# A change to a kernel

A Trainium2 kernel in Tile. Each change is traced through the code before it is run; then its result is given, and at the end why.

## The inputs

From the reference program:

~~~python
D_MODEL = 1024
BATCH = 1
SEQ = 256
DEPTH = 2
N_A_LAYERS = DEPTH // 2
N_B_LAYERS = DEPTH - N_A_LAYERS
MEM_TOKENS = 256
D_FF = 2816
HEAD_DIM = 64
MEM_HEADS = 4
MEM_WIDTH = MEM_HEADS * HEAD_DIM
MLSTM_HEADS = 4
MLSTM_HEAD_DIM = 192
MLSTM_WIDTH = MLSTM_HEADS * MLSTM_HEAD_DIM
MLSTM_CHUNK = 128
CONV_WIDTH = 4
DILATED_GROUPS = ((128, 1), (512, 4), (2048, 16))
HEADS_PER_GROUP = 4
N_DIL_HEADS = HEADS_PER_GROUP * len(DILATED_GROUPS)
DIL_WIDTH = N_DIL_HEADS * HEAD_DIM
A_IN_WIDTH = 4 * MLSTM_WIDTH + 2 * MLSTM_HEADS + MEM_WIDTH
B_IN_WIDTH = DIL_WIDTH + MEM_WIDTH
NUM_BUCKETS = 32
MAX_DISTANCE = 2048
RMS_EPS = 1e-6
NEG_INF = -1e30
ATTN_SCALE = HEAD_DIM ** -0.5
kernel_name = 'yoco_mlstm_dilated_macaron_hybrid'
_drawn_inputs = setup_inputs
def setup_inputs(seed: int = 0) -> dict:
    key = jax.random.key(seed)
    ks = iter(jax.random.split(key, 40))
    nrm = lambda shape, scale: jax.random.normal(next(ks), shape, jnp.float32) * scale
    gain = lambda shape: 1.0 + nrm(shape, 0.02)
    D, F = D_MODEL, D_FF
    return {
        'x': nrm((BATCH, SEQ, D), 1.0),
        'mem': nrm((BATCH, MEM_TOKENS, D), 1.0),
        'ffn1_norm': gain((DEPTH, D)),
        'ffn1_w_gate': nrm((DEPTH, D, F), D ** -0.5),
        'ffn1_w_up': nrm((DEPTH, D, F), D ** -0.5),
        'ffn1_w_down': nrm((DEPTH, F, D), F ** -0.5),
        'ffn2_norm': gain((DEPTH, D)),
        'ffn2_w_gate': nrm((DEPTH, D, F), D ** -0.5),
        'ffn2_w_up': nrm((DEPTH, D, F), D ** -0.5),
        'ffn2_w_down': nrm((DEPTH, F, D), F ** -0.5),
        'mix_norm': gain((DEPTH, D)),
        'mem_norm': gain((DEPTH, D)),
        'w_mem_kv': nrm((DEPTH, D, 2 * MEM_WIDTH), D ** -0.5),
        'mem_q_norm': gain((DEPTH, HEAD_DIM)),
        'mem_k_norm': gain((DEPTH, HEAD_DIM)),
        'a_w_in': nrm((N_A_LAYERS, D, A_IN_WIDTH), D ** -0.5),
        'a_conv': nrm((N_A_LAYERS, CONV_WIDTH, 2 * MLSTM_WIDTH), CONV_WIDTH ** -0.5),
        'a_gate_bias': jnp.concatenate([nrm((N_A_LAYERS, MLSTM_HEADS), 0.1),
                                        3.0 + nrm((N_A_LAYERS, MLSTM_HEADS), 0.5)], axis=-1),
        'a_h_norm': gain((N_A_LAYERS, MLSTM_HEADS, MLSTM_HEAD_DIM)),
        'a_w_out': nrm((N_A_LAYERS, MLSTM_WIDTH + MEM_WIDTH, D), (MLSTM_WIDTH + MEM_WIDTH) ** -0.5),
        'b_w_q': nrm((N_B_LAYERS, D, B_IN_WIDTH), D ** -0.5),
        'b_q_norm': gain((N_B_LAYERS, HEAD_DIM)),
        'b_w_out': nrm((N_B_LAYERS, DIL_WIDTH + MEM_WIDTH, D), (DIL_WIDTH + MEM_WIDTH) ** -0.5),
        'kv_norm': gain((D,)),
        'w_kv': nrm((D, 2 * DIL_WIDTH), D ** -0.5),
        'kv_k_norm': gain((HEAD_DIM,)),
        'rel_bias': nrm((NUM_BUCKETS, N_DIL_HEADS), 0.3),
    }
def setup_inputs(seed=0):
    import zlib
    import numpy as np
    out = dict(_drawn_inputs(seed))
    spreads = {}
    factors = {'ffn1_norm': 4.447,
     'ffn2_norm': 5.416,
     'mix_norm': 3.933,
     'mem_norm': 8.0,
     'mem_q_norm': 8.0,
     'mem_k_norm': 8.0,
     'a_h_norm': 6.461,
     'b_q_norm': 8.0,
     'kv_norm': 8.0,
     'kv_k_norm': 8.0,
     'rel_bias': 2.822}
    for name, (base, spread) in spreads.items():
        noise = np.random.default_rng([zlib.crc32(name.encode()), seed]).standard_normal(out[name].shape)
        drawn = base * np.exp(spread * noise) if base else spread * noise
        out[name] = __import__('jax').numpy.asarray(drawn.astype(out[name].dtype))
    for name, factor in factors.items():
        out[name] = (out[name] * factor).astype(out[name].dtype)
    return out
~~~

## The kernel

This version passes the check below. Parts that the changes do not touch are left out, as marked.

~~~python
from contextlib import ExitStack
import numpy as np
import concourse.bass as bass
import concourse.tile as tile
from concourse import mybir
F32 = mybir.dt.float32
F32R = mybir.dt.float32r
BF16 = mybir.dt.bfloat16
AF = mybir.ActivationFunctionType
ALU = mybir.AluOpType
AX = mybir.AxisListType
PSUM = bass.MemoryType.PSUM
DRAM = bass.MemoryType.DRAM
P = 128
D = 1024
NK = D // P
# ... lines 17 to 24 left out
RING = 8
RAW = 6
AHEAD = 3
SLACK = 0.8
LATER = 1.5
EARLY = 0.0
WARM = 9
def turned(layer, which, b):
    return b < NB - 1 and ((layer, which) != (0, 1) or b > 1)
MEMORY = {(0, 1, 4): 0, (1, 1, 4): 1}
TAIL = 3
A_ORDER = (6, 7, 0, 1, 2, 3, 4, 5)
B_ORDER = (0, 2, 4, 6, 7, 1, 3, 5)
def _stream():
    units = []
    def proj(key, name, index, cols, each):
        k = 0
        while k < NK:
            n = min(each, NK - k)
            width = n * sum(b - a for _, a, b in cols)
            units.append((key + (k,), (name, index, cols, k, n), width))
# ... lines 46 to 51 left out
    def memory(layer):
        for m in range(2):
            units.append((("memT", layer, m), ("memT", None, None, m, 1), D))
        single(("mkv", layer), "w_mem_kv", layer, 0, 512, 2)
    def ffn(layer, which):
        g, u, d = (f"ffn{which}_w_{s}" for s in ("gate", "up", "down"))
        def gu(b):
            lo, hi = b * FB, (b + 1) * FB
            proj(("gu", layer, which, b), None, layer, ((g, lo, hi), (u, lo, hi)), 2)
        def dn(b):
            for c in range(2):
                rows = "turned" if turned(layer, which, b) else None
                units.append((("dn", layer, which, b, c), (d, layer, rows, 2 * b + c, 1), D))
# ... lines 65 to 74 stand in the diff
    ffn(0, 1)
    single(("a", "gq"), "a_gq", None, 0, 264, 3)
    for key, lo in (("q0", 0), ("k0", MW), ("v0", 2 * MW),
                    ("q1", 384), ("k1", MW + 384), ("v1", 2 * MW + 384),
# ... lines 79 to 81 left out
    ffn(0, 2)
    for b in range(3):
        single(("kv", b), "w_kv", None, b * 512, (b + 1) * 512, 2)
    ffn(1, 1)
# ... lines 86 to 90 left out
def _pack(units, w):
    parts = []
    for _, src, _ in units:
# ... lines 94 to 102 left out
        for cname, lo, hi in cols:
            a = w[cname][index] if index is not None else w[cname]
            pieces.append(a[k * P:(k + n) * P, lo:hi].reshape(n, P, hi - lo))
        parts.append(np.concatenate(pieces, axis=2).transpose(1, 0, 2).reshape(-1))
    return np.concatenate(parts)
def _bucket(dist):
    max_exact = 16
    d_f = np.maximum(dist, 1).astype(np.float32)
    large = max_exact + (np.log(d_f / np.float32(max_exact)) / np.float32(np.log(2048 / max_exact))
                         * np.float32(16)).astype(np.int32)
    large = np.minimum(large, 31)
    return np.where(dist < max_exact, dist, large)
def _consts():
# ... lines 116 to 124 stand in the diff
    mask = np.zeros((P, 384), np.float32)
# ... lines 126 to 132 stand in the diff
    a[-1] = [-step, n]
    return bass.AP(ap.tensor, ap.offset + (n - 1) * step, a)
class _Model:
    COST = {"scalar": (0.03, 0.9e-3), "vector": (0.07, 1.04e-3), "gpsimd": (0.24, 0.8e-3)}
# ... lines 137 to 146 left out
        self.banks = set()
        self.table = None
        self.latest = 0.0
        self.window, self.columns, self.fast = 0, 0.0, False
# ... lines 151 to 153 left out
        lo = ap.offset % a[0][0] if a[0][0] else ap.offset
        hi = lo + 1
# ... lines 156 to 161 left out
    def ready(self, ap, write=False, engine=None):
        name, lo, hi = self.span(ap)
# ... lines 164 to 167 left out
    def lag(self, before, engine, written=True):
# ... lines 169 to 172 left out
        name, lo, hi = self.span(ap)
# ... lines 174 to 178 left out
    def tile(self, key, bufs, t, bank=False):
        held = self.slots.setdefault(key, [])
        base = 0.0
        if len(held) >= bufs:
            old = held.pop(0)
            b, marks = self.marks.pop(old, (0.0, ()))
            base = max([b] + [m[2] + 0.2 for m in marks])
        held.append(t.tensor.name)
        if bank:
            self.banks.add(t.tensor.name)
        self.marks[t.tensor.name] = (base, [])
    def free(self, key, bufs):
        held = self.slots.get(key, [])
# ... lines 192 to 197 left out
        at = max([self.ready(a, False, "tensor") for a in ins] +
                 [self.ready(a, True, "tensor") for a in outs] + [self.clock["tensor"]])
# ... lines 200 to 205 left out
    def run(self, engine, cost, outs, ins, delay=0.0):
        at = max([self.ready(a, False, engine) for a in ins] +
                 [self.ready(a, True, engine) for a in outs] + [0.0])
# ... lines 209 to 219 left out
        self.model, self.name, self.engine = model, name, engine
# ... lines 221 to 255 left out
        self.model, self.pool, self.bufs, self.bank = model, pool, bufs, bank
    def tile(self, shape, dtype, tag=None, bufs=None, name=None):
        kw = {k: v for k, v in (("tag", tag), ("bufs", bufs)) if v is not None}
        t = self.pool.tile(shape, dtype, name=name, **kw)
        self.model.tile((id(self), tag or name), bufs or self.bufs, t[:], self.bank)
        return t
# ... lines 262 to 270 left out
class _Kernel:
    def __init__(self, tc, ctx, io, out, units):
        self.model = _Model()
        self.tc, self.nc, self.io, self.out = tc, _Engines(self.model, tc.nc), io, out
# ... lines 275 to 277 left out
        self.offset = []
        off = 0
        for _, src, width in units:
            self.offset.append(off)
            off += P * width
        self.tiles = {}
# ... lines 284 to 291 left out
        self.bank = 0
        self.holder = [None, None]
        def pool(name, bufs=1, **kw):
            return self.pool(ctx, name, bufs, **kw)
        self.const = pool("const")
        self.keep = pool("keep")
        self.rawp = pool("raw", RAW)
        self.ring = pool("ring", RING)
        self.work = pool("work", 2)
        self.small = pool("small", 8)
        self.mm = pool("mm", 2, space=PSUM)
        self.tp = pool("tp", 2, space=PSUM)
        self.acc = pool("acc", 4, space=PSUM)
        self.dram = pool("dram", space=DRAM)
        self.banks = {"tp": self.tp, "acc": self.acc}
        self.held = {"tp": 0, "acc": 0}
    def pool(self, ctx, name, bufs=1, **kw):
# ... lines 309 to 313 left out
    def spawn(self, steps):
        c = _Chain(steps, self.now)
        self.side.append(c)
        return c
# ... lines 318 to 347 left out
    def finish(self, *chains):
        for c in chains:
            while c is not None and not c.done:
                e = self.earliest() if not self.nested else c
                self.step(c if c.ready <= e.ready else e)
    def wait(self, *chains):
        for c in chains:
            while not c.done:
                self.model.latest = max(self.model.latest, c.ready + 0.01)
                yield
    def when(self, *aps):
        self.model.latest = max([self.model.latest] + [self.model.ready(a) for a in aps])
        yield
    def psum(self, pool, shape, name):
        p, waited = self.banks[pool], 0.0
        while True:
            if self.held[pool] >= p.bufs:
                yield 0.05
                continue
            t = self.model.free((id(p), pool), p.bufs) - EARLY
            if t <= max(self.now, waited):
                break
            waited = t
            self.model.latest = max(self.model.latest, t)
            yield
        self.held[pool] += 1
        return p.tile(shape, F32, tag=pool, name=name)
    def leave(self, pool):
        self.held[pool] -= 1
    def load_unit(self):
        i, self.loaded = self.loaded, self.loaded + 1
        width = self.units[i][2]
        raw = self.rawp.tile([P, 1024], F32, tag="raw", name=f"raw{i}")
        o = self.offset[i]
        src = self.io["wts"][o:o + P * width].rearrange("(p w) -> p w", p=P)
        for s in self.parts(i):
            self.nc.sync.dma_start(raw[:, s], src[:, s])
        self.raw[i] = raw
    def parts(self, i):
        n = self.units[i][2]
        return [slice(0, n // 2), slice(n // 2, n)] if i == 0 else [slice(0, n)]
    def emit_unit(self):
        i, self.next = self.next, self.next + 1
        key, _, width = self.units[i]
        hi = self.ring.tile([P, 1024], F32R, tag="hi", name=f"hi{i}")
        lo = self.ring.tile([P, 1024], F32R, tag="lo", name=f"lo{i}")
# ... lines 394 to 411 left out
        self.tiles[i] = (hi, lo, c)
# ... lines 413 to 426 left out
        at = max(model.ready(self.raw[i][:, :self.units[i][2]]),
                 model.free((id(self.ring), "hi"), RING), model.free((id(self.ring), "lo"), RING))
# ... lines 429 to 436 left out
        hi, lo, chain = self.tiles[i]
# ... lines 438 to 446 left out
    def matmul(self, out, lhsT, rhs, start, stop):
        self.pe.matmul(out, lhsT=lhsT, rhs=rhs, start=start, stop=stop)
        n = out.free_size()
        columns = n if lhsT.dtype == F32R else 4 * n
        self.model.product(columns, max(columns, 4 * lhsT.free_size()) if columns > n else n,
                           lhsT.partition_size(), [out], [lhsT, rhs])
    def transpose(self, out, in_, ident):
        self.pe.transpose(out, in_, ident)
        self.model.product(2 * P, 2 * P, P, [out], [in_])
# ... lines 456 to 465 left out
    def rpow(self, ss, n, scale):
# ... lines 467 to 469 left out
        nc.gpsimd.tensor_scalar(e[:, :n], ss, scale, EPS, ALU.mult, ALU.add)
        nc.gpsimd.tensor_tensor(r[:, :n], e[:, :n], self.mhalf[:, :n], ALU.pow)
        return r
    def rms(self, src, out, later=LATER):
        nc = self.nc
        yield from self.when(src)
        yield later
        ss = self.small.tile([P, 2], F32, tag="ss", name="ss")
        for h in range(2):
            junk = self.work.tile([P, 512], BF16, tag="junk", name="junk")
            nc.scalar.activation(junk, src[:, h * 512:(h + 1) * 512], AF.Square, scale=1.0 / 32.0,
                                 accum_out=ss[:, h:h + 1])
# ... lines 482 to 492 stand in the diff
            yield from self.split(hi[:, s, :], lo[:, s, :], ps[:, :len(chunks), :])
            self.leave("tp")
            return
        for j, c in enumerate(chunks):
            nc.scalar.activation(hi[:, c, :], ps[:, j, :], AF.Copy, scale=gain[:, c:c + 1])
            if j == 0:
                yield
        for j, c in enumerate(chunks):
# ... lines 501 to 512 stand in the diff
            yield from self.wait(self.normed[t][0])
# ... lines 514 to 524 stand in the diff
        return after
    def head_norm(self, src, n, out, rstd):
        nc = self.nc
        sq = self.work.tile([P, 512], F32, tag="sq", name="sq")
        nc.scalar.activation(sq[:, :n * 64], src, AF.Square, scale=rstd)
        nc.vector.tensor_scalar(out, src, rstd, None, ALU.mult)
        yield FREE
        ss = self.small.tile([P, 8], F32, tag="hss", name="hss")
        nc.vector.tensor_reduce(ss[:, :n], sq[:, :n * 64].rearrange("p (h e) -> p h e", e=64),
                                AX.X, ALU.add)
# ... lines 535 to 552 left out
            mt = self.work.tile([P, D], F32, tag="mem", name="mt")
# ... lines 554 to 579 left out
        self.bank = 1 - b
        ps = self.bank_of(b, str(key[0]))
# ... lines 582 to 585 left out
    def opening(self, ps, key):
        nc = self.nc
        self.xT = [self.xt_tiles(t) for t in range(2)]
        gain = self.gains[0]
# ... lines 590 to 630 left out
    def ffn(self, layer, which, after, memory=None):
        with ExitStack() as ctx:
            self.ffn_in(layer, which, after, memory, self.pool(ctx, f"ffn{layer}{which}"))
    def ffn_in(self, layer, which, after, memory, fp):
        nc = self.nc
        acc, chains, hT, blocks, made = [], {}, {}, {}, {}
        def activated(ps, t, out):
            yield from self.wait(self.stats[t])
            rstd = self.rstd[t]
            sil = self.work.tile([P, FB], F32, tag="ta", bufs=4, name="sil")
# ... lines 641 to 646 left out
                h = self.work.tile([P, FB], F32, tag="ta", bufs=4, name="h")
# ... lines 648 to 660 left out
                h = self.work.tile([P, FB], F32, tag="ta", bufs=4, name="h")
# ... lines 662 to 667 left out
        def placed(b, before):
            yield from self.wait(*before)
# ... lines 670 to 691 left out
        def dn(b, t):
            if len(acc) == t:
                self.freed_bank(*[made[t, i] for i in range(2)])
                acc.append([self.acc.tile([P, 512], F32, tag="acc", name=f"acc{t}{h}")
                            for h in range(2)])
            self.finish(chains.pop((b, t)))
            parts = hT.pop((b, t))
            last = b == NB - 1
            pairs = [(c, h) for h in range(2) for c in range(2)] if last else \
                    [(c, h) for c in range(2) for h in range(2)]
            for n, (c, h) in enumerate(pairs):
                wh, wl = self.get("dn", layer, which, b, c)
                self.until(max(self.model.ready(a) for a in (wl, parts[c][1])))
                f = slice(h * 512, (h + 1) * 512)
                self.mm3(acc[t][h], parts[c], (wh[:, f], wl[:, f]),
                         b == 0 and c == 0, last and c == 1)
                if last and n % 2:
                    nc.vector.scalar_tensor_tensor(self.x[t][:, f], acc[t][h], 0.5, self.x[t][:, f],
                                                   ALU.mult, ALU.add)
                    after(t, h)
                if h == 1:
                    self.release("dn", layer, which, b, c)
                self.tick()
        for b in range(NB - 1):
            if (layer, which, b) == (0, 1, 0):
                ps = [self.acc.tile([P, 512], F32, tag="acc", name="gups") for _ in range(2)]
                self.opening(ps, ("gu", 0, 1, 0))
                for t in range(2):
                    follow(0, t, self.spawn(hidden(0, t)(ps[t])))
                continue
            if (layer, which, b) == (0, 1, 1):
                ps = [self.acc.tile([P, 512], F32, tag="acc", name="gups") for _ in range(2)]
                self.both(ps, ("gu", 0, 1, 1))
                for t in range(2):
                    follow(1, t, self.spawn(hidden(1, t)(ps[t])))
# ... lines 727 to 737 stand in the diff
        dn(NB - 2, 0)
        dn(NB - 1, 0)
        for b in range(NB - 3, NB):
            dn(b, 1)
    def memory_kv(self, layer, pool):
# ... lines 743 to 745 left out
        mk = self.mk[layer]
        chains = []
        def keys(m):
            def steps(ps):
                kn = self.work.tile([P, 512], F32, tag="kn", name="kn")
                yield from self.wait(self.mem_stats[m])
# ... lines 752 to 761 left out
        ps, xT = [], []
        for k in range(0, NK, 2):
            for m in range(2):
# ... lines 765 to 771 left out
                for j in range(2):
                    s = slice(j * 512, (j + 1) * 512)
                    self.mm3(ps[m], (hi[:, k + j, :], lo[:, k + j, :]), (wh[:, s], wl[:, s]),
                             k + j == 0, k + j == NK - 1)
                self.release("mkv", layer, k)
                if k + 2 == NK:
                    self.release("memT", layer, m)
                    self.holder[m] = self.spawn(keys(m)(ps[m]))
                    chains.append(self.holder[m])
                self.tick()
        return kmT, vm, chains
    def memory_attn(self, qT, rq, mem, dst):
        nc = self.nc
        kmT, vm, chains = mem
# ... lines 786 to 798 stand in the diff
            yield
            both = self.work.tile([P, 2, 512], F32, tag="mem", name="mp")
            p = both[:, 0, :].rearrange("p (c m) -> p c m", c=2)
            pT = both[:, 1, :].rearrange("p (b t) -> p b t", b=4)
            den = self.small.tile([P, 2], F32, tag="den", name="den")
            for c in range(2):
                nc.scalar.activation(p[:, c, :], ps[:, c, :], AF.Exp, bias=nm[:, c:c + 1],
                                     scale=rq[:, j, c:c + 1], accum_out=den[:, c:c + 1])
            self.leave("acc")
            yield
# ... lines 809 to 814 stand in the diff
                    self.transpose(tp[:, 2 * c + m, :], p[:, c, m * P:(m + 1) * P], self.ident)
# ... lines 816 to 822 stand in the diff
            for m in range(2):
# ... lines 824 to 830 stand in the diff
    def out_part(self, key, t, acc, haT, order, chunks, after=None):
        nc = self.nc
        last = chunks[-1] == order[-1]
        pairs = [(c, h) for c in chunks for h in range(2)]
        if last:
            pairs = pairs[:-2 * TAIL] + [(c, h) for h in range(2) for c in chunks[-TAIL:]]
        for c, h in pairs:
            wh, wl = self.get(key, c)
            self.until(max(self.model.ready(a) for a in (wl, haT[c][1])))
            f = slice(h * 512, (h + 1) * 512)
            self.mm3(acc[h], haT[c], (wh[:, f], wl[:, f]),
# ... lines 842 to 850 left out
    def mixer_a(self, after):
        nc, io = self.nc, self.io
        with ExitStack() as ctx:
            mp = self.pool(ctx, "ma")
# ... lines 855 to 861 left out
            nc.sync.dma_start(hgain, bass.AP(hg.tensor, hg.offset, [[0, P], [1, MW]]))
            mq, mem = self.mq[0], self.mem
            vx = mp.tile([P, 2, 4, DK + 1], F32, name="vx")
            nc.gpsimd.memset(vx[:, :, :, DK:DK + 1], 1.0)
            qT = [mp.tile([P, 3, 256], F32, name=f"qT{i}") for i in range(2)]
            kT = [mp.tile([P, 3, 256], F32, name=f"kT{i}") for i in range(2)]
            qmT = [mp.tile([P, 2, P], F32, name=f"qmT{t}") for t in range(2)]
            rq = [mp.tile([P, 4], F32, name=f"rqa{t}") for t in range(2)]
            haM = [[mp.tile([P, 2, P], F32R, name=f"ham{t}{i}") for i in range(2)]
                   for t in range(2)]
            g = mp.tile([P, 2, 8], F32, name="g")
            ab = mp.tile([P, 2, 4], F32, name="ab")
# ... lines 874 to 879 stand in the diff
            def query(t):
                def steps(ps):
                    yield from self.wait(self.stats[t])
                    rstd = self.rstd[t]
                    nc.vector.scalar_tensor_tensor(g[:, t, :], ps[:, 256:264], rstd, gbias,
                                                   ALU.mult, ALU.add)
                    qn = self.work.tile([P, 512], F32, tag="kn", name="qn")
                    yield from self.query_rms(ps[:, :256], 4, qn[:, :256], rq[t], rstd)
                    yield
                    tp = yield from self.psum("tp", [P, 4, P], "tpq")
                    for c in range(2):
                        self.transpose(tp[:, c, :], qn[:, c * P:(c + 1) * P], self.ident)
# ... lines 892 to 895 left out
            def gates():
# ... lines 897 to 901 left out
                nc.scalar.activation(ab, ab, AF.Ln, bias=1.0)
                yield
                nc.vector.tensor_tensor(nlf, nlf, ab, ALU.add)
                yield
                pu = yield from self.psum("acc", [P, 512], "pu")
                self.matmul(pu[0:4, 0:P], nlf[:, 0, :], self.tri, True, False)
                self.matmul(pu[0:4, 0:P], g[:, 0, 0:4], self.ident, False, True)
                self.matmul(pu[0:4, P:2 * P], nlf[:, 0, :], self.ones, True, False)
                self.matmul(pu[0:4, P:2 * P], nlf[:, 1, :], self.tri, False, False)
                self.matmul(pu[0:4, P:2 * P], g[:, 1, 0:4], self.ident, False, True)
                nc.vector.tensor_copy(uT, pu[0:4, :256])
# ... lines 913 to 918 stand in the diff
                    for a, o in ((uT, 0), (ncg, 4)):
                        self.transpose(tpu[:, 8 * t + o:8 * t + o + 4], a[:, t * P:(t + 1) * P],
                                       self.ident[0:4, 0:4])
                nc.vector.tensor_copy(uc, tpu[:, :16].rearrange("p (t c) -> p t c", t=2))
                self.leave("tp")
                nc.vector.tensor_tensor(em, uc[:, :, 0:4], g[:, :, 0:4], ALU.subtract)
                nc.vector.tensor_tensor(em, em, uc[:, :, 4:8], ALU.add)
                yield
                nc.scalar.activation(em, em, AF.Exp)
            def conv(pre, base, dst):
                yield from self.when(*pre)
# ... lines 930 to 945 left out
            def qk(name, base, dst, between=lambda t: None):
                pre = []
                def copy(t):
                    def steps(ps):
                        pr = self.work.tile([P, 384], F32, tag="ta", bufs=4, name="pre")
                        nc.scalar.activation(pr, ps[:, :384], AF.Copy, scale=self.rstd[t])
                        pre.append(pr)
                        yield
                    return steps
# ... lines 955 to 958 left out
                return self.spawn(conv(pre, base, dst))
            def vproj(pair):
                def copy(t):
                    def steps(ps):
                        nc.scalar.activation(vx[:, t, 2 * pair:2 * pair + 2, 0:DK],
                                             ps[:, :384].rearrange("p (h e) -> p h e", h=2),
                                             AF.Copy, scale=self.rstd[t])
                        yield
                    return steps
                for t in range(2):
                    c = self.block(t, ("a", f"v{pair}"), 384, 2, copy(t))
# ... lines 970 to 984 stand in the diff
                    nc.gpsimd.affine_select(e[:, s], e[:, s], pattern=[[1, P]],
                                            compare_op=ALU.is_ge, fill=0.0, base=0,
                                            channel_multiplier=-1)
                yield
                yield from self.wait(*wait)
                yield from self.when(kT[pair], qT[pair], e)
                ps = yield from self.psum("acc", [P, 512], "sc")
                parts = ((0, slice(0, P)), (1, slice(0, 64))) if j == 0 else \
                        ((1, slice(64, P)), (2, slice(0, P)))
                for cols, s, t in ((slice(0, 256), slice(0, P), slice(0, 256)),
                                   (slice(256, 384), slice(P, 256), slice(P, 256))):
# ... lines 996 to 1009 left out
                den = self.small.tile([P, 2], F32, tag="dn", name="dn")
# ... lines 1011 to 1031 left out
            def heads(pair, wait):
                return [self.spawn(head(2 * pair + j, wait)) for j in range(2)]
            def oproj(pair, wait, ts):
                def gated(t):
                    def steps(ps):
                        sg = self.work.tile([P, 384], F32, tag="ta", bufs=4, name="sg")
                        nc.scalar.activation(sg, ps[:, :384], AF.Sigmoid, scale=self.rstd[t])
                        yield from self.wait(*wait)
# ... lines 1040 to 1044 left out
            def turned(t, parts):
                for chunks, waits in parts:
                    yield from self.wait(*waits)
# ... lines 1048 to 1051 left out
            def remember(t):
                yield from self.wait(*memory_chains[:t])
# ... lines 1054 to 1059 left out
            waits = [qk("q0", 0, qT[0], first_block), qk("k0", 6, kT[0])]
# ... lines 1061 to 1065 left out
            waits = [qk("q1", 3, qT[1]), qk("k1", 9, kT[1])]
# ... lines 1067 to 1072 left out
            for t in range(2):
                gated1 = oproj(1, chains1, [t])[0]
                tiles = self.xt_tiles(t)
# ... lines 1076 to 1080 left out
            acc = [[self.acc.tile([P, 512], F32, tag="acc", name=f"oacc{t}{h}") for h in range(2)]
# ... lines 1082 to 1085 left out
            for t in range(2):
                self.finish(rest[t])
                self.out_part("ao", t, acc[t], haT[t], A_ORDER, A_ORDER[5:], after)
    def shared_kv(self, again):
        nc, io = self.nc, self.io
        kp = self.shared
        self.kT = kp.tile([P, 6, 256], F32, name="kTs")
        self.v = kp.tile([P, 2, MW], F32, name="vs")
        self.bias = kp.tile([P, 12, 256], F32, name="bias")
        rel = kp.tile([32, 12], F32, name="rel")
        kg = self.kg
# ... lines 1097 to 1105 stand in the diff
            rr = self.work.tile([12, 384], F32, tag="ta", bufs=4, name="rr")
            nc.vector.tensor_tensor(rr, pb[0:12, :384], mask, ALU.add)
            self.leave("tp")
            diag = self.dram.tile([12, 384], F32, name="diag")
            nc.sync.dma_start(diag, rr)
            nc.sync.dma_start(self.bias,
                              bass.AP(diag.tensor, diag.offset, [[1, P], [384, 12], [1, 256]]))
        def taken(b, t):
            nk = (8, 4, 0)[b]
            def steps(ps):
                yield from self.wait(self.stats[t])
# ... lines 1117 to 1138 left out
    def mixer_b(self, after):
        nc, io = self.nc, self.io
        with ExitStack() as ctx:
            mp = self.pool(ctx, "mb")
            qg, mq = self.qg, self.mq[1]
            qT = [mp.tile([P, NK, P], F32, name=f"qTb{t}") for t in range(2)]
            rq = [mp.tile([P, 16], F32, name=f"rqb{t}") for t in range(2)]
            haT = [None, None]
            def query(b, t):
                def steps(ps):
                    qn = self.work.tile([P, 512], F32, tag="kn", name="qn")
                    yield from self.wait(self.stats[t])
                    rstd = self.rstd[t]
                    yield from self.query_rms(ps, 8, qn, rq[t][:, 8 * b:8 * b + 8], rstd)
                    yield
                    tp = yield from self.psum("tp", [P, 4, P], "tpq")
                    for c in range(4):
                        self.transpose(tp[:, c, :], qn[:, c * P:(c + 1) * P], self.ident)
                    if b == 0:
                        nc.scalar.activation(qT[t][:, 0:4, :], tp, AF.Copy, scale=qg)
                    else:
                        nc.scalar.activation(qT[t][:, 4:6, :], tp[:, 0:2, :], AF.Copy, scale=qg)
# ... lines 1161 to 1193 stand in the diff
                den = self.small.tile([P, 1], F32, tag="denb", name="denb")
                nc.scalar.activation(s, s, AF.Exp, bias=nm, accum_out=den)
                yield
                nc.vector.reciprocal(den, den)
                nc.vector.tensor_scalar(s, s, den, None, ALU.mult)
                yield
                blocks = [(g, i) for g in range(3) for i in range(ns)]
                for lo in range(0, len(blocks), 3):
                    tp = yield from self.psum("tp", [P, 4, P], "tpp")
                    for q, (g, i) in enumerate(blocks[lo:lo + 3]):
                        self.transpose(tp[:, q, :], s[:, g, i * P:(i + 1) * P], self.ident)
                    yield
                    pt = self.work.tile([P, 3, P], F32, tag=("hh", "hl")[j % 2], bufs=5, name="pTb")
                    nc.scalar.copy(pt, tp[:, :3, :])
                    self.leave("tp")
                    pT += [pt[:, q, :] for q in range(3)]
            def values(t, p, lanes, pT, before):
                yield from self.wait(*lanes, *before)
                yield from self.when(pT[0][-1], pT[1][-1])
                ns = t + 1
                po = yield from self.psum("acc", [P, 4, P], "po")
                for g in range(3):
                    for i in range(ns):
                        for j in range(2):
                            h = 4 * g + 2 * p + j
                            self.matmul(po[j * 64:(j + 1) * 64, g, :],
                                        self.v[:, i, h * 64:(h + 1) * 64], pT[j][g * ns + i],
                                        i == 0, i == ns - 1)
                yield
                yield from self.split(*(a[:, p:p + 5:2, :] for a in haT[t]), po[:, :3, :])
                self.leave("acc")
            def remember(t, queries, before):
                yield from self.wait(*queries, *before)
                yield from self.memory_attn([qT[t][:, 6 + c, :] for c in range(2)],
                                            rq[t][:, 12:16], self.mem,
                                            lambda: [a[:, 6:8, :] for a in haT[t]])
            lanes, pairs, memory = [[], []], [[], []], [None, None]
            def attention(t):
# ... lines 1232 to 1243 stand in the diff
                chunks = [tuple(a[:, c, :] for a in haT[t]) for c in range(NK)]
                acc = [pool.tile([P, 512], F32, tag=tag, name=f"oacc{t}{h}") for h in range(2)]
                self.finish(pairs[t][0])
                self.out_part("bo", t, acc, chunks, B_ORDER, B_ORDER[:3])
                self.finish(memory[t])
                self.out_part("bo", t, acc, chunks, B_ORDER, B_ORDER[3:5])
                self.finish(pairs[t][1])
                self.out_part("bo", t, acc, chunks, B_ORDER, B_ORDER[5:], after)
# ... lines 1252 to 1254 left out
            out(0, self.mm, "mm")
            out(1, self.mm, "mm")
    def run(self, stop=None):
        nc, io = self.nc, self.io
# ... lines 1259 to 1265 stand in the diff
        nc.vector.memset(warm, 0.0)
        ps = self.tp.tile([P, 512], F32, tag="tp", name="warm")
        for _ in range(WARM):
            self.pe.matmul(ps, lhsT=warm[:, :P], rhs=warm, start=True, stop=True)
        g = self.const.tile([P, 78], F32, name="gains")
        self.gains = [g[:, i * NK:(i + 1) * NK] for i in range(9)]
        heads = [g[:, 72 + i:73 + i] for i in range(6)]
        self.mk, self.mq, self.kg, self.qg = heads[0:2], heads[2:4], heads[4], heads[5]
        self.xraw = [self.work.tile([P, 4, 2 * P], F32, tag="mem", name="xraw") for _ in range(2)]
        def load_xT(q):
            nc.sync.dma_start(self.xraw[q // 2][:, 2 * (q % 2):2 * (q % 2) + 2, :], io["xT"][q])
        def load_x(t):
            self.x.append(self.keep.tile([P, D], F32, name=f"x{t}"))
            nc.sync.dma_start(self.x[t], io["x"][0, t * P:(t + 1) * P, :])
            self.rstd[t] = self.keep.tile([P, 1], F32, tag=f"rstd{t}", bufs=2, name="rstd")
        nc.scalar.dma_start(g, io["gains"])
        table = self.const.tile([P, 1], F32, name="table")
# ... lines 1283 to 1286 left out
        self.load_unit()
        c = self.const.tile([P, 384], F32, name="consts")
        self.ident, self.tri, self.ones = (c[:, i * P:(i + 1) * P] for i in range(3))
        load_x(0)
# ... lines 1291 to 1298 stand in the diff
        then = self.then
        def memory(layer, pool):
            if layer == 0:
                self.memory_stats()
            self.mem = self.memory_kv(layer, pool)
        with ExitStack() as ctx:
            pool = self.pool(ctx, "memory")
            self.ffn(0, 1, store if stop == 1 else then(1), lambda: memory(0, pool))
            if stop == 1:
                return
            self.mixer_a(store if stop == 2 else then(2))
        if stop == 2:
# ... lines 1311 to 1317 stand in the diff
            self.ffn(1, 1, store if stop == 4 else then(5), lambda: memory(1, self.shared))
            if stop == 4:
                return
            self.mixer_b(store if stop == 5 else then(6))
        if stop == 5:
            return
        self.ffn(1, 2, store)
_PLAIN = ["x", "mem", "a_gate_bias", "a_h_norm", "rel_bias"]
def _arrays(inputs):
    w = {k: np.asarray(v) for k, v in inputs.items()}
# ... lines 1328 to 1345 left out
def _program(tc, units, io, out, stop=None):
# ... lines 1347 to 1349 left out
def kernel(**inputs):
# ... lines 1351 to 1354 left out
    io = {k: nc.dram_tensor(f"in_{k}", a.shape, mybir.dt.from_np(a.dtype), kind="ExternalInput").ap()
# ... lines 1356 to 1361 left out
~~~

## The check

Each version is built for the chip and then run in the instruction-level simulator with its race detector on. The run must end, and the outputs must be finite and agree with the reference within bounds. A version can fail by a data race, a semaphore race, a deadlock, NaN or inf, wrong values, a read of memory that it has not written, or a refusal by the build. The simulator fills memory that was never written with NaN and refuses most reads of bytes that still belong to an earlier tile. Tile gives a tile its slot at its first write; tiles of one tag take their slots in the order in which the code first writes them, while other ready work may be reordered; a deadlock over slots is found when the kernel is built. The race detector takes semaphore waits and drains, with what follows from them, as order. Queue order serves between TensorE's matmuls and transposes, except in the row-tile case below; on another engine it does not order a compute instruction's write after an earlier compute instruction's read, whatever the distance. It also counts as data races, when nothing orders them, two engines on one PSUM bank and 32-partition quadrant, reads included; two matmuls from different row tiles of one tiling mode into one bank and quadrant; and two Pool instructions in which different Q7 cores both read or both write the same 16 partitions, the cores being counted from each operand's start partition. A wait on an engine's compute instruction covers its earlier compute instructions. Most reads of SBUF or PSUM bytes last written under another tensor's name are refused, padding included.

## Change 1, to the kernel above

~~~diff
--- before.py
+++ after.py
@@ -65,10 +65,10 @@
         gu(0)
         for b in range(1, NB - 1):
             gu(b)
+            if b > 1:
+                dn(b - 2)
             if (layer, which, b) in MEMORY:
                 memory(MEMORY[layer, which, b])
-            if b > 1:
-                dn(b - 2)
         gu(NB - 1)
         for b in range(NB - 3, NB):
             dn(b)
@@ -116,9 +116,6 @@
     ident = np.eye(P, dtype=np.float32)
     tri = np.triu(np.ones((P, P), np.float32))
     ones = np.ones((P, P), np.float32)
-    sel = np.zeros((P, 4, P), np.float32)
-    for h in range(4):
-        sel[h, h] = 1.0
     d = np.arange(384) - 127
     hot = np.zeros((P, 384), np.float32)
     hot[_bucket(np.maximum(d, 0)), np.arange(384)] = 1.0
@@ -126,7 +123,7 @@
     for h in range(12):
         window, dil = GROUPS[h // 4]
         mask[h] = np.where((d >= 0) & (d <= window) & (d % dil == 0), 0.0, NEG)
-    return np.concatenate([ident, tri, ones, sel.reshape(P, 512), hot, mask], axis=1)
+    return np.concatenate([ident, tri, ones, hot, mask], axis=1)
 def _rev(ap):
     a = [list(e) for e in ap.ap]
     step, n = a[-1]
@@ -482,11 +479,14 @@
         yield
         nc.gpsimd.tensor_scalar(out, ss[:, 0:1], ss[:, 1:2], EPS, ALU.add, ALU.add)
         nc.gpsimd.tensor_tensor(out, out, self.mhalf[:, 0:1], ALU.pow)
-    def transposed(self, src, hi, lo, chunks, gain=None):
+    def transposed(self, src, hi, lo, chunks, gain=None, kept=None, old=False):
         nc = self.nc
-        ps = yield from self.psum("tp", [P, 4, P], "tps")
-        for j, c in enumerate(chunks):
-            self.transpose(ps[:, j, :], src[:, c * P:(c + 1) * P], self.ident)
+        if old:
+            ps = kept[:, chunks[0]:chunks[-1] + 1, :]
+        else:
+            ps = yield from self.psum("tp", [P, 4, P], "tps")
+            for j, c in enumerate(chunks):
+                self.transpose(ps[:, j, :], src[:, c * P:(c + 1) * P], self.ident)
         yield
         if gain is None:
             s = slice(chunks[0], chunks[-1] + 1)
@@ -501,12 +501,15 @@
             g = gain[:, c:c + 1]
             nc.vector.scalar_tensor_tensor(lo[:, c, :], ps[:, j, :], g, hi[:, c, :].bitcast(F32),
                                            ALU.mult, ALU.subtract)
-        self.leave("tp")
+        if kept is not None and not old:
+            nc.scalar.copy(kept[:, chunks[0]:chunks[-1] + 1, :], ps)
+        if not old:
+            self.leave("tp")
     def xt_tiles(self, t):
         hi = self.keep.tile([P, NK, P], F32R, tag=f"xh{t}", name=f"xh{t}")
         lo = self.keep.tile([P, NK, P], F32R, tag=f"xl{t}", name=f"xl{t}")
         return hi, lo
-    def norm(self, t, h, gain, later):
+    def norm(self, t, h, gain, later, keep, old):
         if h == 0:
             self.xT[t] = self.xt_tiles(t)
         else:
@@ -514,11 +517,14 @@
         yield from self.when(self.x[t][:, h * 512:(h + 1) * 512])
         if later:
             yield later
-        yield from self.transposed(self.x[t], *self.xT[t], [4 * h + j for j in range(4)], gain)
-    def then(self, gain, old=False, later=0.0):
+        if keep and h == 0:
+            self.kept[t] = self.work.tile([P, NK, P], F32, tag="mem", name="xr")
+        yield from self.transposed(self.x[t], *self.xT[t], [4 * h + j for j in range(4)], gain,
+                                   self.kept[t] if keep or old else None, old)
+    def then(self, gain, old=False, keep=False, later=0.0):
         def after(t, h):
             self.normed[t] = self.normed[t][:1] if h else []
-            self.normed[t].append(self.spawn(self.norm(t, h, self.gains[gain], t * later)))
+            self.normed[t].append(self.spawn(self.norm(t, h, self.gains[gain], t * later, keep, old)))
             if h and not old:
                 self.rstd[t] = self.keep.tile([P, 1], F32, tag=f"rstd{t}", bufs=2, name="rstd")
                 self.stats[t] = self.spawn(self.rms(self.x[t], self.rstd[t], LATER + later))
@@ -727,11 +733,11 @@
             else:
                 for t in range(2):
                     gu(b, t)
-            if (layer, which, b) in MEMORY:
-                memory()
             if 1 < b < NB - 1:
                 for t in range(2):
                     dn(b - 2, t)
+                    if t == 0 and (layer, which, b) in MEMORY:
+                        memory()
         gu(NB - 1, 0)
         dn(NB - 3, 0)
         gu(NB - 1, 1)
@@ -786,13 +792,15 @@
         yield from self.wait(*chains)
         yield from self.when(kmT, vm, *qT)
         rq = rq.rearrange("p (c j) -> p j c", j=2)
-        turned = []
+        scores, turned = [], []
         for j in range(2):
-            r = slice(j * 64, (j + 1) * 64)
-            ps = yield from self.psum("acc", [P, 2, 256], "ms")
-            for c in range(2):
+            scores.append((yield from self.psum("acc", [P, 2, 256], "ms")))
+        for c in range(2):
+            for j, ps in enumerate(scores):
+                r = slice(j * 64, (j + 1) * 64)
                 self.matmul(ps[:, c, :], qT[c][r, :], kmT[r, c, :], True, True)
-            yield
+        yield
+        for j, ps in enumerate(scores):
             nm = self.small.tile([P, 2], F32, tag="nm", name="nm")
             nc.vector.tensor_reduce(nm, ps, AX.X, ALU.max, negate=True)
             nc.vector.tensor_tensor(nm, nm, rq[:, j, :], ALU.mult)
@@ -809,6 +817,8 @@
             nc.vector.reciprocal(den, den)
             nc.vector.tensor_tensor(p, p, den.unsqueeze(2).to_broadcast([P, 2, 256]), ALU.mult)
             yield
+            turned.append((p, pT))
+        for p, pT in turned:
             tp = yield from self.psum("tp", [P, 4, P], "tpp")
             for c in range(2):
                 for m in range(2):
@@ -816,7 +826,6 @@
             yield
             nc.scalar.copy(pT, tp)
             self.leave("tp")
-            turned.append(pT)
             yield
         po = yield from self.psum("acc", [P, 4, P], "po")
         for c in range(2):
@@ -824,7 +833,7 @@
                 for j in range(2):
                     h = 2 * c + j
                     self.matmul(po[j * 64:(j + 1) * 64, c, :], vm[:, m, h * 64:(h + 1) * 64],
-                                turned[j][:, 2 * c + m, :], m == 0, m == 1)
+                                turned[j][1][:, 2 * c + m, :], m == 0, m == 1)
         yield
         yield from self.split(*dst(), po[:, :2, :])
         self.leave("acc")
@@ -874,6 +883,7 @@
             nlf = mp.tile([P, 2, 4], F32, name="nlf")
             uT = mp.tile([4, 256], F32, name="uT")
             ncg = mp.tile([4, 256], F32, name="ncg")
+            ncb = mp.tile([P, 4, 256], F32, name="ncb")
             uc = mp.tile([P, 2, 8], F32, name="uc")
             em = mp.tile([P, 2, 4], F32, name="em")
             ha = [mp.tile([P, MW], F32, name=f"ha{t}") for t in range(2)]
@@ -913,6 +923,9 @@
                 self.leave("acc")
                 nc.vector.tensor_tensor_scan(ncg, uT, uT, 0.0, ALU.max, ALU.max)
                 nc.vector.tensor_scalar(ncg, ncg, -1.0, None, ALU.mult)
+                spread = self.dram.tile([4, 256], F32, name="spread")
+                nc.sync.dma_start(spread, ncg)
+                nc.sync.dma_start(ncb, bass.AP(spread.tensor, spread.offset, [[0, P], [256, 4], [1, 256]]))
                 yield
                 tpu = yield from self.psum("tp", [P, 512], "tpu")
                 for t in range(2):
@@ -970,15 +983,12 @@
                 self.finish(c)
             def head(h, wait):
                 pair, j = divmod(h, 2)
-                yield from self.when(uc, ncg)
-                pe = yield from self.psum("acc", [P, 512], "pe")
-                self.matmul(pe[:, :256], self.sel[0:4, h * P:(h + 1) * P], ncg, True, True)
+                yield from self.when(uc, ncb)
                 e = self.work.tile([P, 384], F32, tag="hh", bufs=5, name="e")
-                nc.vector.tensor_scalar(e[:, 0:256], pe[:, 0:256], uc[:, 0, h:h + 1], 0.0,
+                nc.vector.tensor_scalar(e[:, 0:256], ncb[:, h, :], uc[:, 0, h:h + 1], 0.0,
                                         ALU.add, ALU.min)
-                nc.vector.tensor_scalar(e[:, 256:384], pe[:, P:256], uc[:, 1, h:h + 1], 0.0,
+                nc.vector.tensor_scalar(e[:, 256:384], ncb[:, h, P:256], uc[:, 1, h:h + 1], 0.0,
                                         ALU.add, ALU.min)
-                self.leave("acc")
                 yield
                 nc.scalar.activation(e, e, AF.Exp)
                 for s in (slice(0, P), slice(256, 384)):
@@ -1097,9 +1107,9 @@
         def biases():
             nc.sync.dma_start(rel, io["rel_bias"])
             hot = self.work.tile([32, 384], F32, tag="ta", bufs=4, name="hot")
-            nc.sync.dma_start(hot, io["consts"][0:32, 896:1280])
+            nc.sync.dma_start(hot, io["consts"][0:32, 384:768])
             mask = self.work.tile([12, 384], F32, tag="ta", bufs=4, name="mask")
-            nc.sync.dma_start(mask, io["consts"][0:12, 1280:1664])
+            nc.sync.dma_start(mask, io["consts"][0:12, 768:1152])
             yield 8.0
             pb = yield from self.psum("tp", [P, 512], "pb")
             self.matmul(pb[0:12, :384], rel, hot, True, True)
@@ -1161,33 +1171,43 @@
                         nc.scalar.activation(qT[t][:, 6:8, :], tp[:, 2:4, :], AF.Copy, scale=mq)
                     self.leave("tp")
                 return steps
-            def attend(t, j, queries, before, pT):
+            def score(t, p, queries, before, out):
                 yield from self.wait(*queries, *before)
                 yield from self.when(qT[t], rq[t])
+                n = (t + 1) * P
+                lanes = range(2 * p, 2 * p + 2)
+                if t == 0:
+                    banks = []
+                    for _ in lanes:
+                        banks.append((yield from self.psum("acc", [P, 4, P], "pa")))
+                    ps = [[bank[:, g, :] for g in range(3)] for bank in banks]
+                    tiles = [self.work.tile([P, 3, P], F32, tag="ta", bufs=4, name="s")
+                             for _ in lanes]
+                else:
+                    banks = []
+                    for _ in range(3):
+                        banks.append((yield from self.psum("acc", [P, 2, 256], "pa")))
+                    ps = [[banks[j][:, 0, :], banks[j][:, 1, :], banks[2][:, j, :]] for j in range(2)]
+                    tiles = [mp.tile([P, 3, 256], F32, tag="s", bufs=2, name="s") for _ in lanes]
+                for g in range(3):
+                    for i, j in enumerate(lanes):
+                        h = 4 * g + j
+                        r = slice((h % 2) * 64, (h % 2) * 64 + 64)
+                        self.matmul(ps[i][g], qT[t][r, h // 2, :], self.kT[r, h // 2, :n], True, True)
+                yield
+                for i, j in enumerate(lanes):
+                    for g in range(3):
+                        h = 4 * g + j
+                        nc.vector.scalar_tensor_tensor(tiles[i][:, g, :], ps[i][g],
+                                                       rq[t][:, h:h + 1], _rev(self.bias[:, h, :n]),
+                                                       ALU.mult, ALU.add)
+                for _ in banks:
+                    self.leave("acc")
+                out.extend(tiles)
+            def attend(t, j, scored, tiles, pT):
+                yield from self.wait(scored)
                 ns = t + 1
-                n = ns * P
-                if t == 0:
-                    s = self.work.tile([P, 3, P], F32, tag="ta", bufs=4, name="s")
-                    pa = yield from self.psum("acc", [P, 4, P], "pa")
-                    ps = [pa[:, g, :] for g in range(3)]
-                else:
-                    s = mp.tile([P, 3, 256], F32, tag="s", bufs=2, name="s")
-                    pa = yield from self.psum("acc", [P, 2, 256], "pa")
-                    pb = yield from self.psum("acc", [P, 2, 256], "pb")
-                    ps = [pa[:, 0, :], pa[:, 1, :], pb[:, 0, :]]
-                for g in range(3):
-                    h = 4 * g + j
-                    r = slice((h % 2) * 64, (h % 2) * 64 + 64)
-                    self.matmul(ps[g], qT[t][r, h // 2, :], self.kT[r, h // 2, :n], True, True)
-                yield
-                for g in range(3):
-                    h = 4 * g + j
-                    nc.vector.scalar_tensor_tensor(s[:, g, :], ps[g], rq[t][:, h:h + 1],
-                                                   _rev(self.bias[:, h, :n]),
-                                                   ALU.mult, ALU.add)
-                self.leave("acc")
-                if t:
-                    self.leave("acc")
+                s = tiles[j % 2]
                 nm = self.small.tile([P, 1], F32, tag="nmb", name="nmb")
                 nc.vector.tensor_reduce(nm, s, AX.XY, ALU.max, negate=True)
                 yield
@@ -1232,12 +1252,12 @@
                 queries = [self.block(t, ("bq", b), 512, 2, query(b, t)) for b in range(2)]
                 haT[t] = self.xt_tiles(t)
                 for p in range(2):
-                    pT = [[], []]
+                    pT, tiles = [[], []], []
+                    before = lanes[0][2 * p:2 * p + 2] + pairs[0][p:p + 1] if t else []
+                    before += lanes[t][:2] if t and p else []
+                    scored = self.spawn(score(t, p, queries, before, tiles))
                     for j in range(2):
-                        before = [lanes[t - 1][2 * p + j]] if t else []
-                        before += lanes[t][j:j + 1] if t and p else []
-                        before += pairs[0][p:p + 1] if t else []
-                        lanes[t].append(self.spawn(attend(t, 2 * p + j, queries, before, pT[j])))
+                        lanes[t].append(self.spawn(attend(t, 2 * p + j, scored, tiles, pT[j])))
                     pairs[t].append(self.spawn(values(t, p, lanes[t][2 * p:], pT, [])))
                 memory[t] = self.spawn(remember(t, queries, memory[:t]))
             def out(t, pool, tag):
@@ -1259,7 +1279,7 @@
         self.x, self.xT = [], [None, None]
         self.rstd, self.stats, self.normed = [None, None], [None, None], [[], []]
         self.mem_rstd = [self.keep.tile([P, 1], F32, name=f"memr{m}") for m in range(2)]
-        self.mem_stats = [None, None]
+        self.mem_stats, self.kept = [None, None], [None, None]
         self.mhalf = self.const.tile([P, 16], F32, name="mhalf")
         nc.gpsimd.memset(self.mhalf, -0.5)
         warm = self.const.tile([P, 512], BF16, name="warm")
@@ -1291,8 +1311,6 @@
         self.load_unit()
         load_x(1)
         nc.sync.dma_start(c, io["consts"][:, 0:3 * P])
-        self.sel = self.const.tile([4, 512], F32, name="sel")
-        nc.sync.dma_start(self.sel, io["consts"][0:4, 384:896])
         def store(t, h):
             f = slice(h * 512, (h + 1) * 512)
             nc.sync.dma_start(self.out[0, t * P:(t + 1) * P, f], self.x[t][:, f])
@@ -1311,7 +1329,7 @@
             return
         with ExitStack() as ctx:
             self.shared = self.pool(ctx, "shared")
-            self.ffn(0, 2, store if stop == 3 else then(3))
+            self.ffn(0, 2, store if stop == 3 else then(3, keep=True))
             if stop == 3:
                 return
             self.shared_kv(then(4, True))
~~~

### Trace

1. Hunks in order.
- `_stream`: `dn(b - 2)` units now precede the `memory` units at b = 4.
- `_consts`: `sel` dropped; `hot` and `mask` move down 512 columns.
- `transposed`, `norm`, `then`: new `keep`/`old` path; tile `xr` [P, 8, 128] F32, pool `work`, tag "mem"; a ScalarE copy out of the "tp" bank.
- `ffn_in`: `memory()` moves between `dn(b - 2, 0)` and `dn(b - 2, 1)`.
- `memory_attn`: both "acc" score banks taken first; transposes moved after both softmaxes.
- `mixer_a`: `ncb` [P, 4, 256], DRAM tile `spread`, two DMAs; the `pe` matmul and its bank go.
- `biases`: new `consts` offsets.
- `mixer_b`: `score` split from `attend`; "acc" banks 2 or 3 per pair; tags "ta", "s".
- `run`: `self.kept`, `self.sel` load removed, `then(3, keep=True)`.

2. Constants. ident, tri, ones fill 0:384, `hot` 384:768, `mask` 768:1152. The loads read `0:32, 384:768` and `0:12, 768:1152`, which agree. `self.sel` had one printed reader, the removed matmul.

3. Stream order against use. At (0, 1, 4) the stream is gu(4), dn(2, c0), dn(2, c1), memT 0, memT 1, mkv k = 0, 2, 4, 6. Use is gu(4, t0), gu(4, t1), dn(2, t0), memory, dn(2, t1). From group to group (gu, dn, memory), first uses follow the stream. Does `RING = 8` hold them? The dn units stay live until dn(2, t1), the memT units until `k + 2 == NK`. That is 2 + 2, plus 4 mkv at most: 8 slots, and each mkv is released per k. The gu(4) units have had both uses. The bodies of `get` and `release` are left out.

4. The kept path. `then(4, True)` in the passing code already set `old`, but only to skip `rms`. Now `norm` passes `old` on, and `ps = kept[:, chunks[0]:chunks[-1] + 1, :]`. Writers: norm(t, 0) copies chunks 0:4, norm(t, 1) waits on `self.normed[t][0]` and copies 4:8 into the same `xr`. All 8 chunks are written under that name, ungained, as the reader needs. The source is [P, 4, P], the destination matches. VectorE and ScalarE both read the "tp" bank; the Trainium skill, PSUM — Partial Sum Buffer, counts two readers on one bank and quadrant as a collision. Both are reads of one tile `tps`, and Tile serializes same-bank pairs of two engines within a tensor. `leave("tp")` is skipped exactly when no bank was taken.

5. Tag "mem" while `xr` lives. Two slots of 4096 bytes; `xr` is 8 × 128 × 4 = 4096, so nothing grows. Both slots are held from the end of ffn(0, 2) to the `again` calls in `shared_kv`. The other users are `xraw` (opening), `mt` (layer 0 only) and `mp` (the mixers). The printed tiles that `shared_kv` takes from `work` use "ta". Does the reader follow the writer in trace order? The old norm at h = 0 waits only on `x[t]`. The lines of `shared_kv` that call `again`, and its kv blocks that consume gain-3 `xT`, are left out; `xt_tiles(t)` has one slot per tag, so the old norm's hi write follows those blocks' reads.

6. `memory_attn` banks. Two "acc" banks are held, one `leave("acc")` per j remains. Matmul j = 0 reads partitions 0:64, j = 1 reads 64:128: two row tiles, now alternating, each into its own tile `scores[j]`, so its own bank. Two `mp` tiles, p0 and p1, fill both "mem" slots until the `po` matmuls; pT is the other half of the same tile, so no third slot is needed. `remember` waits on the earlier memory chain. `turned[j][1]` is pT.

7. `ncb`. `spread` receives all of `ncg` after the negation. The pattern [[0, P], [256, 4], [1, 256]] repeats the source only and ends at element 1023 of 1024. `ncb[p, h, :] = ncg[h, :]`, what `sel` picked. The pattern is built on `spread.tensor`, so Tile sees the read after the write. The new operands are SBUF fp32 with a pointer scalar on partition 0. The removed `psum` and `leave` go together. Growth is 4 KiB in "ma", less 2 KiB for `sel`; the total cannot be formed.

8. `score`, t = 0. p = 0: lanes 0, 1; h = 4g + j, so h % 2 = j % 2. Lane i = 0 reads partitions 0:64 into `banks[0]`, lane 1 reads 64:128 into `banks[1]`. One row tile per bank. p = 1 is the same with lanes 2, 3. Four "ta" tiles can be live in 4 slots, first written in lane order, each freed by its `attend`.

9. `score`, t = 1. `ps = [[banks[j][:, 0, :], banks[j][:, 1, :], banks[2][:, j, :]] ...]`. With p = 0:
- g = 0: h = 0 (rows 0:64) to bank 0; h = 1 (rows 64:128) to bank 1.
- g = 1: h = 4 to bank 0; h = 5 to bank 1.
- g = 2: h = 8, rows 0:64, to `banks[2][:, 0, :]`; h = 9, rows 64:128, to `banks[2][:, 1, :]`.

[P, 2, 256] F32 is 2048 bytes, one bank. Both outputs span 128 partitions, so all four quadrants. The last two matmuls have K = 64, M = 128, the same tiling mode, different row tiles, and are issued back to back. Does a wait separate them? They write disjoint columns and no `yield` or other engine lies between. h = 8 and h = 9 both read `qT[1][:, 4, :]` and `kT[:, 4, :]`, written by the same instructions, so h = 9 brings no wait that could follow from h = 8. Tile gives two TensorE instructions queue order only. The Trainium skill, PSUM — Partial Sum Buffer, states that different row tiles cannot use one bank at once and that software must synchronise them. The old `attend` gave each lane its own `pa` and `pb`. The pair is unordered; p = 1 repeats it with h = 10 and 11.

10. Values and slots in `score`. Each matmul has start and stop, so clearing the bank's bits leaves the earlier data. Tag "s" has 2 slots, and p = 1 waits on `lanes[t][:2]`. Could chains stall in `psum`, each holding part of 4 "acc" banks? score(1, 0) needs 3 and a memory chain 2; with 2 and 1 held, one more is free for either, and the memory chain then leaves. Holdings of 2, 1 and 1 with a `po` clear when `values` leaves. Tiles taken by `self.acc.tile` directly are not counted in `held`; two such accumulator tiles are live in ffn when `memory()` now runs, but `memory_kv`'s bank lines are left out, and `holder` points at the mm banks.

11. Weighing. Constants, ring, kept path, `ncb` and memory attention close on printed lines or rest on lines left out. A slot deadlock at build is possible with the larger "acc" holdings, yet no cycle was shown. The two row tiles writing `banks[2]` in score at t = 1 meet on every schedule. The build should succeed and the detector should report that bank conflict in `mixer_b`.

Verdict before the run: it fails with a data race (chance of passing: 7 in 100).

### Result

The version failed with a data race.

~~~text
PsumBankConflict: PSUM bank conflict (core 0): PE WRITE(pa_7064) and the earlier PE WRITE(pa_7064) both use PSUM bank 6, partitions 0-31, and nothing orders them: the earlier instruction is PE instruction #3548 and engine PE is only synchronized with PE instructions through #3536. PSUM collision: two Tensor Engine matmuls from different row tiles (stationary operands at SBUF partitions 0 and 64, tiling mode 64x128) write the same PSUM bank quadrant (partitions 0-127 and 0-127) without ordering. The PE array runs different row tiles of one tiling mode concurrently; on trn2 this is NRT error 1004 (PSUM_COLLISION) at 4 or more fp32 columns per matmul and silently wrong sums at 1-2 columns.
Prior Instruction I-7071 :  PE Matmult wait:S[Activation_49]>=624 out=[dt.float32@pa_7064_set:[[512, 128], [1, 256]]] in=[dt.float32@kTs_4720_set+1024:[[1536, 64], [1, 256]], dt.float32@qTb1_6699_set+512:[[1024, 64], [1, 128]]] start_tensor_calc=True stop_tensor_calc=True tile_size=(64, 128) tile_position=(0, 0) 
Current Instruction I-7072 :  PE Matmult out=[dt.float32@pa_7064_set+256:[[512, 128], [1, 256]]] in=[dt.float32@kTs_4720_set+99328:[[1536, 64], [1, 256]], dt.float32@qTb1_6699_set+66048:[[1024, 64], [1, 128]]] start_tensor_calc=True stop_tensor_calc=True tile_size=(64, 128) tile_position=(64, 0)  update:S[PE_49]+=3
~~~

## Trying a fix

Step 9 found this: pa_7064 is `banks[2]`. I-7071 is h = 8 from row tile (0, 0), I-7072 is h = 9 from (64, 0), columns 256 on. A repair can give each bank one row tile; two rounds need no fourth bank of "acc".

~~~diff
--- before.py
+++ after.py
@@ -1186,20 +1186,23 @@
                 else:
                     banks = []
-                    for _ in range(3):
+                    for _ in lanes:
                         banks.append((yield from self.psum("acc", [P, 2, 256], "pa")))
-                    ps = [[banks[j][:, 0, :], banks[j][:, 1, :], banks[2][:, j, :]] for j in range(2)]
+                    ps = [[bank[:, g % 2, :] for g in range(3)] for bank in banks]
                     tiles = [mp.tile([P, 3, 256], F32, tag="s", bufs=2, name="s") for _ in lanes]
-                for g in range(3):
+                for gs in ((range(2), range(2, 3)) if t else (range(3),)):
+                    if gs[0]:
+                        yield
+                    for g in gs:
+                        for i, j in enumerate(lanes):
+                            h = 4 * g + j
+                            r = slice((h % 2) * 64, (h % 2) * 64 + 64)
+                            self.matmul(ps[i][g], qT[t][r, h // 2, :], self.kT[r, h // 2, :n], True, True)
+                    yield
                     for i, j in enumerate(lanes):
-                        h = 4 * g + j
-                        r = slice((h % 2) * 64, (h % 2) * 64 + 64)
-                        self.matmul(ps[i][g], qT[t][r, h // 2, :], self.kT[r, h // 2, :n], True, True)
-                yield
-                for i, j in enumerate(lanes):
-                    for g in range(3):
-                        h = 4 * g + j
-                        nc.vector.scalar_tensor_tensor(tiles[i][:, g, :], ps[i][g],
-                                                       rq[t][:, h:h + 1], _rev(self.bias[:, h, :n]),
-                                                       ALU.mult, ALU.add)
+                        for g in gs:
+                            h = 4 * g + j
+                            nc.vector.scalar_tensor_tensor(tiles[i][:, g, :], ps[i][g],
+                                                           rq[t][:, h:h + 1], _rev(self.bias[:, h, :n]),
+                                                           ALU.mult, ALU.add)
                 for _ in banks:
                     self.leave("acc")
~~~

Lane 0 now uses only rows 0:64 and `banks[0]`, lane 1 only rows 64:128 and `banks[1]`, also for p = 1. The g = 2 matmul overwrites columns 0:256 after VectorE's reads of g = 0 and 1; Tile orders both pairs within the tile. The holding falls from three banks to two, so slot pressure does not grow. Left-out lines and later layers may still hide a fault. Chance of passing: 85 in 100.

The patched version passed the check.

The patched version passed, so the bank conflict is gone; it was not run on a chip. The patch cures the fault: each bank of `score` now serves one row tile. That was not the only possible repair: a semaphore wait that orders h = 9 after h = 8 would also have met the rule. Both lanes' g = 2 matmuls now follow VectorE's reads of g = 0 and 1, so the six matmuls no longer go out in one run, though the lanes still alternate. The change's other hunks were not tested alone.

## Why change 1 failed

The rule is that matmuls from different row tiles of one tiling mode do not write the same bank and 32-partition quadrant unless a wait or an explicit drain separates them. The Trainium skill, PSUM — Partial Sum Buffer, states that different row tiles cannot use one bank at once and that software must synchronise them; disjoint columns do not help.

The earlier `attend` was protected because `pa` and `pb` belonged to one lane, whose heads share `h % 2` and so one row tile.

A chip would be harmed: that page reports error 1004 at 4 or more fp32 columns, and these matmuls write 256 (not run on a chip).

The trace in hindsight. Step 9 decided it: the missing wait between h = 8 and h = 9 in `banks[2]`.

Step 10 is false in "two such accumulator tiles are live": `dn(0, 0)` and `dn(0, 1)` ran at b = 2, two tiles each, so four are live at b = 4.

Step 10's stall check omitted score(1, 0), score(0, 1) and a memory chain holding 2, 1, 1. The failing version's build finished, so neither that stall nor step 11's slot deadlock arose there. In the patched version score(1, 0) asks for two banks, and it passed.

Steps 3, 5 and 10 rested on left-out lines, as did step 9's claim about the writers of `kT`, whose conclusion the absent wait in I-7072 bears out. The failing run did not check values; the patched version's outputs agreed with the reference within bounds.

To carry over. When a change packs the outputs of several matmuls with K below 128 into fewer PSUM tiles, list for each bank and 32-partition quadrant the start partition of every matmul's operands. Where operands of one tiling mode start in different row tiles, such as partitions 0 and 64, outputs that share a quadrant need separate banks, or a wait or an explicit drain between the matmuls, even with disjoint columns.
